# A change to a kernel

A Trainium2 kernel in raw Bass. Each change is traced through the code before it is run; then its result is given, and at the end why.

## The inputs

From the reference program:

~~~python
D_MODEL = 1024
BATCH = 1
SEQ = 256
DEPTH = 2
CTX_LEN = 256
GRID_W = 64
CONV_DIM = 512
CONV_K = 31
NA_HEADS = 8
HEAD_DIM = 64
NA_DIM = NA_HEADS * HEAD_DIM
NA_KH_MAX = 8
NA_KW = 16
ROPE_THETA = 10000.0
FFN_DIM = 2816
FFN_CONV_K = 3
N_BRANCH = 2
EPS = 1e-6
GLU_END = 2 * CONV_DIM
QKV_END = GLU_END + 3 * NA_DIM
IN_DIM = QKV_END + N_BRANCH * D_MODEL
N_MIXERS = 2
SB_HEADS = 16
SB_HEAD_DIM = D_MODEL // SB_HEADS
Q_BLOCK = 128
D_RNN = (D_MODEL * 5) // 4
LRU_BLOCKS = 10
LRU_BLOCK_W = D_RNN // LRU_BLOCKS
CONV_W = 4
LRU_C = 8.0
D_FF = ((8 * D_MODEL // 3 + 127) // 128) * 128
N_SUB = 3
MACARON_W = 0.5
N_SB_LAYERS = (DEPTH + 1) // 2
N_LRU_LAYERS = DEPTH // 2
_drawn_inputs = setup_inputs
def setup_inputs(seed=0):
    out = dict(first_inputs(seed))
    for name, value in second_inputs(seed + 1).items():
        if name != "x":
            out[name + "_2"] = value
    return out
def setup_inputs(seed=0):
    import zlib
    import numpy as np
    out = dict(_drawn_inputs(seed))
    spreads = {}
    factors = {'norm1_g': 8.0,
     'conv_dw_b': 6.096,
     'conv_ln_g': 8.0,
     'conv_ln_b': 8.0,
     'na_rpb': 8.0,
     'norm2_g': 5.443,
     'ffn_dw_b': 4.849,
     'lru_b_r_2': 7.524,
     'lru_b_i_2': 3.331,
     'final_norm_g_2': 2.803}
    for name, (base, spread) in spreads.items():
        noise = np.random.default_rng([zlib.crc32(name.encode()), seed]).standard_normal(out[name].shape)
        drawn = base * np.exp(spread * noise) if base else spread * noise
        out[name] = jnp.asarray(drawn.astype(out[name].dtype))
    for name, factor in factors.items():
        out[name] = (out[name] * factor).astype(out[name].dtype)
    return out
~~~

## The kernel

This version passes the check below. Parts that the changes do not touch are left out, as marked.

~~~python
from contextlib import ExitStack
from dataclasses import dataclass
import numpy as np
import concourse.bass as bass
from concourse import mybir
P = 128
D = 1024
T = 256
DC = D // P
GRID_W = 64
CONV_C, CONV_K = 4, 31
PAD = CONV_K // 2
UW = T + 2 * PAD + 2
HD = 64
NA_H, NA_C = 8, 4
SB_H = 16
FC = 22
FA = 12
RC = 10
LRU_SLAB = (3, 2)
# ... lines 21 to 27 stand in the diff
EPS = 1e-6
N_MOD_A, N_MOD_B = 6 * D // 256, 9 * D // 256
N_MOD = 2 * N_MOD_A + 2 * N_MOD_B
N_FIRST = 8
N_DOUBLE = N_MOD_A + 9
SERIES = 10
IDLE_MM = 28
F32 = mybir.dt.float32
F32R = mybir.dt.float32r
ALU = mybir.AluOpType
ACT = mybir.ActivationFunctionType
RADD = bass.bass_isa.ReduceOp.add
AXX = mybir.AxisListType.X
def param_columns():
    at, n = {}, 0
    sizes = []
    for l in range(2):
        sizes += [(f"b_ada{l}", 48), (f"norm1{l}", 8), (f"norm2{l}", 8), (f"conv_w{l}", CONV_C * CONV_K),
# ... lines 46 to 50 left out
        at[name] = (n, k)
# ... lines 52 to 59 left out
class Stage:
# ... lines 61 to 67 left out
    g0: int = 0
    m0: int = 0
    e0: int = 0
# ... lines 71 to 75 left out
def build(nc, a):
# ... lines 77 to 81 left out
    def norm(x, kind, l, v, need, dest="h"):
        plan.append(("norm", dict(x=x, kind=kind, l=l, v=v, need=need, dest=dest)))
    def layer_a(l, x):
# ... lines 85 to 92 left out
        stage("v", a[f"w_v{l}"], SLAB, 1, mods=int(early), arg=dict(dst="v" if rope else "vc", conv=(l, 4, 6), heads=NA_H))
        stage("gate", a[f"w_gate{l}"], SLAB, 4, mods=int(l == 0), arg=dict(l=l, ctx=x == "ctx"))
        stage("merge", a[f"w_merge{l}"], SLAB, 2, mods=1 + (l == 0))
# ... lines 96 to 99 left out
        for part in range(2):
            stage("down", a[f"w_down{l}{part}"], (FA, FC - FA)[part] * P, 4, kc=(FA, FC - FA)[part], mods=int(early),
                  arg=dict(x=x, kind="a", l=l, v=5, need=(l + 1) * N_MOD_A, part=part))
    def ffn_b(l, f, sub, mods=1):
# ... lines 104 to 106 left out
        for part in range(2):
            stage("down", a[f"w_dn{l}{f}{part}"], (FA, FC - FA)[part] * P, 4, kc=(FA, FC - FA)[part],
                  arg=dict(x="x", kind="b", l=l, v=3 * sub + 2, need=base + 12, part=part, half=True))
# ... lines 110 to 113 left out
    stage("v", a["w_v1"], SLAB, 1, arg=dict(dst="vc", conv=None, heads=NA_H))
# ... lines 115 to 136 left out
    of_kind, seen, before, n_h, n_bias, had_x = {}, {}, None, 0, 0, False
# ... lines 138 to 185 left out
    with ExitStack() as ctx:
        def sb(name, shape, dt=F32):
            return ctx.enter_context(nc.sbuf_tensor(name, shape, dt))
        def sem(name):
            return ctx.enter_context(nc.semaphore(name))
        raw = sb("raw", [P, 2, SLAB])
        w_hi = sb("w_hi", [P, 2, SLAB], F32R)
        w_lo = sb("w_lo", [P, 2, SLAB], F32R)
# ... lines 194 to 198 left out
        e_hi, e_lo = e_both[:, 0], e_both[:, 1]
# ... lines 200 to 242 left out
        pb = [ctx.enter_context(nc.psum_tensor(f"bank_pair{k}", [P, 2, 512], F32)) for k in range(2)]
        ps_t = ctx.enter_context(nc.psum_tensor("ps_t", [P, 2, 512], F32))
        ps_o = ctx.enter_context(nc.psum_tensor("ps_o", [P, 2, 512], F32))
# ... lines 246 to 256 left out
        hi_ready, lo_ready = sem("hi_ready"), sem("lo_ready")
        half_done = sem("half_done")
# ... lines 259 to 273 left out
        ln_sum, ln_centred, ln_sq, ln_var, ln_ms, ln_std = (sem(f"ln_{k}") for k in
                                                            ("sum", "centred", "sq", "var", "ms", "std"))
        ln_scaled, ln_hi, ln_lo = sem("ln_scaled"), sem("ln_hi"), sem("ln_lo")
# ... lines 277 to 279 left out
        att_t, att_tc, att_o, att_hi, att_lo = (sem(f"att_{k}") for k in ("t", "tc", "o", "hi", "lo"))
# ... lines 281 to 302 left out
        def following(s, b, p, last):
            if p == 0:
                return s, b, 1
            if last:
                return (s.nxt, 0, 0) if s.nxt is not None else None
            return s, b + 1, 0
        def after_next(s, b, p, last):
            if last:
                return (s.nxt, 0, p) if s.nxt is not None else None
            return s, b + 1, p
# ... lines 313 to 327 left out
        def _(sp):
# ... lines 329 to 338 left out
            def load(s, b, p):
                g, w = s.g0 + 2 * b + p, s.width[p] // 2
                j = b if s.kind == "lgate" else 2 * b + p
                for f in range(2):
                    wait_up(sp, lo_ready, 2 * g - 3 + f)
# ... lines 344 to 351 left out
            for what, s in plan:
                if what == "norm" and s["kind"] == "fa":
                    sp.wait_ge(att_max, NA_H * n_attn)
# ... lines 355 to 384 left out
        def _(act):
            chain = [0]
            def link(ins):
                chain[0] += 1
                ins.then_inc(act_chain, 1)
                act.wait_ge(act_chain, chain[0])
            def split_hi(nx, f):
# ... lines 392 to 395 left out
                act.wait_ge(raw_in[p][f], 16 * (s.g0 // 2) + 16 + 16 * b)
                wait_up(act, half_done, 2 * g - 3 + f)
# ... lines 398 to 438 left out
            def do_glu(s):
                def body(b, is_first, last):
                    for p in range(2):
                        g, e = s.g0 + 2 * b + p, s.e0 + 2 * b + p
                        prepare(split_hi, s, b, p, last)
                        act.wait_ge(half_done, 2 * g + 2)
                        wait_up(act, glu_mul, e - 1)
                        nc.scalar.activation(scr[:, p, 0, :], pb[p][:, 1, 0:T], ACT.Sigmoid).then_inc(glu_sig, 1)
                sweep(act, s, body)
            def do_q(s):
                r = s.arg
                def body(b, is_first, last):
                    for p in range(2):
# ... lines 452 to 454 left out
                        act.wait_ge(half_done, 2 * g + 2)
# ... lines 456 to 463 left out
            def do_v(s):
                def body(b, is_first, last):
                    for p in range(2):
# ... lines 467 to 469 left out
                        act.wait_ge(half_done, 2 * g + 2)
# ... lines 471 to 477 left out
            def do_gate(s):
                n = s.arg
                i, l, is_ctx = n["i"], n["l"], n["ctx"]
                a0, keys = NA_H * i, 256 if is_ctx else 512
                act.preload_act_table_set("natural_log_exp_and_others")
                def gate_copy(j):
                    act.wait_ge(half_done, 2 * (s.g0 + j) + 2)
                    nc.scalar.activation(gates[:, :, j, :], ps_gate[:, j % 2, :].rearrange("p (c t) -> p c t", c=2),
                                         ACT.Copy).then_inc(gate_copied, 1)
                if not is_ctx:
                    wait_up(act, att_max, a0)
                    load_bias(l, 0)
                    load_bias(l, 1)
                for h in range(NA_H + 2):
                    if h < NA_H:
# ... lines 493 to 496 left out
                        if not is_ctx:
                            act.wait_ge(att_sum, NA_H * n["n_bias"] + h + 1)
                            wait_up(act, att_t, a0 + h - 1)
                            nc.scalar.activation(att_p[:, h % 2, :, 256:512], ps_s[:, :, 256:512], ACT.Copy)\
                                .then_inc(att_cc, 1)
                        act.wait_ge(att_max, a0 + h + 1)
                        if not is_ctx and h + 2 < NA_H:
                            load_bias(l, h + 2)
                        if is_ctx:
                            wait_up(act, att_t, a0 + h - 1)
                        for t in range(2):
                            scores = ps_s[:, t, 0:keys] if is_ctx else att_p[:, h % 2, t, :]
                            ins = nc.scalar.activation(att_p[:, h % 2, t, 0:keys], scores, ACT.Exp,
                                                       bias=small[:, 4 + h % 2, t:t + 1],
                                                       accum_out=small[:, 6 + h % 2, t:t + 1])
                        ins.then_inc(att_exp, 1)
                        split_hi(after_next(s, *at), 0)
                        act.wait_ge(att_inv, a0 + h + 1)
                        for t in range(2):
                            ins = nc.scalar.activation(att_p[:, h % 2, t, 0:keys], att_p[:, h % 2, t, 0:keys], ACT.Copy,
                                                       scale=small[:, 6 + h % 2, 2 + t:3 + t])
                        ins.then_inc(att_norm, 1)
                    if h == NA_H:
                        gate_copy(h - 1)
                    if 1 <= h <= NA_H:
                        k = h - 1
                        act.wait_ge(att_t, a0 + k + 1)
                        wait_up(act, att_o, a0 + k - 1)
# ... lines 525 to 528 left out
                    if h >= 2:
                        c, t = (h - 2) // 2, (h - 2) % 2
                        act.wait_ge(att_o, a0 + h - 1)
                        nc.scalar.activation(e_hi[:, CONV_C + c, P * t:P * (t + 1)], ps_o[:, t, 0:P],
                                             ACT.Copy).then_inc(att_hi, 1)
                    if h == LN_AT:
                        for k in range(2):
                            act.wait_ge(ln_centred, 2 * i + k + 1)
                            nc.scalar.activation(ln_y[:, 2 * k:2 * k + 2, :], cy[:, 2 * k:2 * k + 2, :], ACT.Square)\
                                .then_inc(ln_sq, 1)
                    if h == LN_AT + 1:
                        act.wait_ge(ln_ms, i + 1)
                        link(nc.scalar.activation(ln_r[:, 2, :], ln_r[:, 0, :], ACT.Ln))
                        nc.scalar.activation(ln_r[:, 1, :], ln_r[:, 2, :], ACT.Exp, scale=-0.5).then_inc(ln_std, 1)
                for k in range(CONV_C):
                    act.wait_ge(ln_scaled, CONV_C * i + k + 1)
                    link(nc.scalar.activation(ln_y[:, k, :], cy[:, k, :], ACT.Silu, bias=pcol(f"ln_b{l}", k),
                                              scale=pcol(f"ln_g{l}", k)))
                    nc.scalar.activation(e_hi[:, k, :], ln_y[:, k, :], ACT.Copy).then_inc(ln_hi, 1)
# ... lines 548 to 550 left out
            def do_merge(s):
                def body(b, is_first, last):
                    for p in range(2):
                        prepare(split_hi, s, b, p, last)
                        for f in range(2):
                            k = 2 * (2 * b + p) + f
                            act.wait_ge(gm_sum, 2 * s.e0 + k + 1)
                            nc.scalar.activation(e_hi[:, 8 + k, :], scr2[:, 0, f, :], ACT.Copy).then_inc(gm_hi, 1)
# ... lines 559 to 580 left out
            def do_upa(s):
                l = s.arg["l"]
                taps, fb = pview(f"ffn_w{l}", 3), pview(f"ffn_b{l}", 1)
                def step(b, p, last, has_tail):
# ... lines 585 to 590 left out
                    act.wait_ge(half_done, 2 * g + 2)
# ... lines 592 to 596 left out
                    if has_tail:
                        act.wait_ge(up_mul, e)
                        nc.scalar.activation(e_hi[:, j - 1, :], scr[:, 1 - p, 0, :], ACT.Copy).then_inc(up_hi, 1)
# ... lines 600 to 607 left out
                nc.scalar.activation(e_hi[:, FC - 1, :], scr[:, 1, 0, :], ACT.Copy).then_inc(up_hi, 1)
            def do_upb(s):
                def step(b, p, last, has_tail):
# ... lines 611 to 613 left out
                    if has_tail:
                        act.wait_ge(upb_mul, e)
                        nc.scalar.activation(e_hi[:, j - 1, :], scr[:, 1 - p, 1, :], ACT.Copy).then_inc(upb_hi, 1)
                    act.wait_ge(half_done, 2 * g + 2)
                    nc.scalar.activation(scr[:, p, 0, :], pb[p][:, 0, 0:T], ACT.Silu).then_inc(upb_silu, 1)
# ... lines 619 to 622 left out
                act.wait_ge(upb_mul, s.e0 + FC)
                nc.scalar.activation(e_hi[:, FC - 1, :], scr[:, 1, 1, :], ACT.Copy).then_inc(upb_hi, 1)
# ... lines 625 to 646 left out
            def do_lin(s):
                w = pview("lru_w", 4)
                def step(b, p, last, has_tail):
# ... lines 650 to 652 left out
                    act.wait_ge(half_done, 2 * g + 2)
# ... lines 654 to 656 left out
                    if has_tail:
                        act.wait_ge(lin_tap, 3 * e)
                        nc.scalar.activation(e_hi[:, j - 1, :], l_x[:, j - 1, :], ACT.Copy).then_inc(lin_hi, 1)
# ... lines 660 to 664 left out
                nc.scalar.activation(e_hi[:, RC - 1, :], l_x[:, RC - 1, :], ACT.Copy).then_inc(lin_hi, 1)
# ... lines 666 to 670 left out
            def lru_roots(f):
                part = LRU_PARTS[f]
                act.wait_ge(lru_sq, part.stop)
                t = l_t[:, part.start:part.stop, :]
                nc.scalar.activation(t, t, ACT.Sqrt).then_inc(lru_root, 1)
            def lru_highs(f):
                for j in LRU_PARTS[f]:
                    act.wait_ge(lru_y, j + 1)
                    nc.scalar.activation(e_hi[:, j, :], l_gate[:, j, :], ACT.Copy).then_inc(lru_hi, 1)
            def do_lgate(s):
                def body(b, is_first, last):
                    for p in range(2):
                        prepare(split_hi, s, b, p, last)
                        act.wait_ge(half_done, 2 * (s.g0 + 2 * b + p) + 1)
                        for k, j in enumerate(gate_chunks(b, p)):
                            nc.scalar.activation(l_r[:, j, :], gate_sum(p, 0, k), ACT.Sigmoid, bias=pcol("lru_br", j))
                        act.wait_ge(half_done, 2 * (s.g0 + 2 * b + p) + 2)
# ... lines 688 to 708 left out
        def _(dve):
            chain = [0]
            def link(ins):
                chain[0] += 1
                ins.then_inc(dve_chain, 1)
                dve.wait_ge(dve_chain, chain[0])
            def split_lo(nx, f):
                if nx is None:
                    return
                s, b, p = nx
                g, w = s.g0 + 2 * b + p, s.width[p] // 2
                at = slice(HALF * f, HALF * f + w)
                dve.wait_ge(hi_ready, 2 * g + f + 1)
                nc.vector.tensor_tensor(w_lo[:, p, at], raw[:, p, HALF * f:HALF * f + w], w_hi[:, p, at].bitcast(F32),
                                        ALU.subtract).then_inc(lo_ready, 1)
# ... lines 724 to 801 left out
            def do_norm(n):
# ... lines 803 to 813 left out
                if n["dest"] != "h":
# ... lines 815 to 819 left out
                    if n["before"] is not None:
                        split_lo(late(n), 0)
# ... lines 822 to 826 left out
                for k in range(DC):
                    dve.wait_ge(hn_hi, DC * n["ih"] + k + 1)
                    nc.vector.scalar_tensor_tensor(out=h_lo[:, k, :], in0=nsq[:, k, :], scalar=cols[:, 1, k:k + 1],
                                                   in1=h_hi[:, k, :].bitcast(F32), op0=ALU.add,
                                                   op1=ALU.subtract).then_inc(hn_lo, 1)
                if n["before"] is not None:
                    split_lo(late(n), 0)
            def do_glu(s):
                pad_edges()
                def body(b, is_first, last):
                    for p in range(2):
                        j = 2 * b + p
                        prepare(split_lo, s, b, p, last)
                        dve.wait_ge(glu_sig, s.e0 + j + 1)
                        nc.vector.tensor_tensor(u_pad[:, j, PAD:PAD + T], pb[p][:, 0, 0:T], scr[:, p, 0, :], ALU.mult)\
# ... lines 842 to 844 left out
            conv_n = CONV_C * CONV_K
            def conv_piece(l, k0, i):
                n0, n1 = CONV_AT[k0:k0 + 2]
                w = pview(f"conv_w{l}", CONV_K)
                base = conv_n * i
                if k0 == 0:
                    dve.wait_ge(glu_mul, 4 * (i + 1))
                for n in range(n0, n1):
                    t, j = n // CONV_C, n % CONV_C
                    o, u = cy[:, j, :], u_pad[:, j, t:t + T]
                    if t == 0:
                        ins = nc.vector.tensor_scalar(o, u, w[:, j, 0:1], pcol(f"conv_b{l}", j), ALU.mult, ALU.add)
                    else:
                        dve.wait_ge(conv_tap, base + n - CONV_C + 1)
                        ins = nc.vector.scalar_tensor_tensor(out=o, in0=u, scalar=w[:, j, t:t + 1], in1=o,
                                                             op0=ALU.mult, op1=ALU.add)
                    ins.then_inc(conv_tap, 1)
            conv_i = [0]
            def do_q(s):
                r = s.arg
                def body(b, is_first, last):
                    for p in range(2):
                        j = 2 * (2 * b + p)
                        prepare(split_lo, s, b, p, last)
                        if r["rope"]:
                            dve.wait_ge(r_copied, s.e0 + 2 * b + p + 1)
# ... lines 871 to 876 left out
                        if r["conv"]:
                            conv_piece(r["conv"][0], r["conv"][1] + p, conv_i[0])
                        mods(s, b, p)
                sweep(dve, s, body)
            def do_v(s):
                def body(b, is_first, last):
                    for p in range(2):
                        prepare(split_lo, s, b, p, last)
                        if s.arg["conv"]:
                            conv_piece(s.arg["conv"][0], s.arg["conv"][1] + p, conv_i[0])
                        mods(s, b, p)
                sweep(dve, s, body)
                if s.arg["conv"]:
                    conv_i[0] += 1
            def do_gate(s):
# ... lines 892 to 898 stand in the diff
                            scores = ps_s[:, :, 0:keys]
                        else:
                            wait_up(dve, att_t, a0 + h - 1)
                            dve.wait_ge(bias_in[h % 2], 16 * (NA_H // 2 * n_["n_bias"] + h // 2 + 1))
# ... lines 903 to 930 stand in the diff
                        link(nc.vector.tensor_scalar(ln_r[:, 4, :], ps_o[:, 0, T:2 * T], 1.0 / width, None, ALU.mult))
                        mean = ln_r[:, 4:5, :].broadcast_to([P, 2, T])
                        for k in range(2):
                            nc.vector.tensor_tensor(cy[:, 2 * k:2 * k + 2, :], cy[:, 2 * k:2 * k + 2, :], mean,
                                                    ALU.subtract).then_inc(ln_centred, 1)
                    if h == LN_AT + 1:
# ... lines 937 to 942 stand in the diff
                        newton_rsqrt(ln_r[:, 0, :], ln_r[:, 1, :], ln_r[:, 2, :], ln_r[:, 3, :])
                        for k in range(CONV_C):
                            nc.vector.tensor_tensor(cy[:, k, :], cy[:, k, :], ln_r[:, 3, :], ALU.mult)\
# ... lines 946 to 951 stand in the diff
                        .then_inc(ln_lo, 1)
            def do_merge(s):
                def body(b, is_first, last):
                    for p in range(2):
                        j = 2 * b + p
                        g = s.g0 + j
                        prepare(split_lo, s, b, p, last)
                        for f in range(2):
                            k = 2 * j + f
                            dve.wait_ge(half_done, 2 * g + f + 1)
                            dve.wait_ge(gm_sig, s.e0 + j + 1)
                            wait_up(dve, gm_hi, 2 * s.e0 + k - 1)
                            nc.vector.tensor_tensor(scr[:, f, :, :], pb[p][:, f, :].rearrange("p (c t) -> p c t", c=2),
                                                    gates[:, :, k, :], ALU.mult).then_inc(gm_mul, 1)
                            dve.wait_ge(gm_mul, 2 * s.e0 + k + 1)
                            nc.vector.tensor_tensor(scr2[:, 0, f, :], scr[:, f, 0, :], scr[:, f, 1, :], ALU.add)\
                                .then_inc(gm_sum, 1)
                        for f in range(2):
                            k = 2 * j + f
                            dve.wait_ge(gm_hi, 2 * s.e0 + k + 1)
                            nc.vector.tensor_tensor(e_lo[:, 8 + k, :], scr2[:, 0, f, :], e_hi[:, 8 + k, :].bitcast(F32),
                                                    ALU.subtract).then_inc(gm_lo, 1)
# ... lines 974 to 985 left out
            def do_out(s):
# ... lines 987 to 989 left out
                def body(b, is_first, last):
                    for p in range(2):
                        g = s.g0 + 2 * b + p
                        urgent = last and p == 1 and s.norm_i is not None
                        if urgent:
                            split_lo(following(s, b, p, last), 1)
                            norm_columns(norms[s.norm_i])
                        else:
                            prepare(split_lo, s, b, p, last)
# ... lines 999 to 1002 left out
                        dve.wait_ge(half_done, 2 * g + 2)
                        for q in range(2):
                            k = 2 * (2 * b + p) + q
                            nc.vector.scalar_tensor_tensor(out=x[:, k, :], in0=pb[p][:, q, 0:T],
# ... lines 1007 to 1010 left out
            def do_down(s):
                r = s.arg
                x = res[r["x"]]
                if r["part"] != 1:
                    gate_columns(r, s.x0)
                gate = cols[:, 2, :].unsqueeze(2)
                def body(b, is_first, last):
                    for p in range(2):
                        j = 2 * b + p
                        urgent = last and p == 1 and s.norm_i is not None
                        if urgent:
                            split_lo(following(s, b, p, last), 1)
                            norm_columns(norms[s.norm_i])
                        else:
                            prepare(split_lo, s, b, p, last)
                        dve.wait_ge(half_done, 2 * (s.g0 + j) + 2)
                        if r["part"] == 1:
                            dve.wait_ge(updated, s.x0 - 8 + j + 1)
                        nc.vector.scalar_tensor_tensor(out=x[:, j, :], in0=pb[p][:, 0, 0:T], scalar=gate[:, j, :],
# ... lines 1030 to 1147 left out
            def lru_scan(f):
                part = LRU_PARTS[f]
                at = slice(part.start, part.stop)
                dve.wait_ge(lru_root, f + 1)
                link(nc.vector.tensor_tensor(l_i[:, at, :], l_i[:, at, :], l_t[:, at, :], ALU.mult))
                for j in part:
                    ins = nc.vector.tensor_tensor_scan(l_x[:, j, :], l_r[:, j, :], l_i[:, j, :], 0.0,
                                                       ALU.mult, ALU.add)
                link(ins)
                for j in part:
                    nc.vector.tensor_tensor(l_gate[:, j, :], l_gate[:, j, :], l_x[:, j, :], ALU.mult)\
                        .then_inc(lru_y, 1)
            def lru_lows(f):
                for j in LRU_PARTS[f]:
                    dve.wait_ge(lru_hi, j + 1)
                    nc.vector.tensor_tensor(e_lo[:, j, :], l_gate[:, j, :], e_hi[:, j, :].bitcast(F32), ALU.subtract)\
# ... lines 1164 to 1167 left out
            def do_lgate(s):
                def body(b, is_first, last):
                    for p in range(2):
                        prepare(split_lo, s, b, p, last)
# ... lines 1172 to 1187 left out
            kinds = {"glu": do_glu, "q": do_q, "qr": do_q, "v": do_v, "gate": do_gate, "merge": do_merge, "out": do_out, "down": do_down,
# ... lines 1189 to 1193 left out
        def _(pe):
# ... lines 1195 to 1197 left out
            def mm3(out, l, r, start, stop):
                nc.tensor.matmul(out, l[0], r[0], start=start, stop=False)
                nc.tensor.matmul(out, l[0], r[1], start=False, stop=False)
                return nc.tensor.matmul(out, l[1], r[0], start=False, stop=stop)
# ... lines 1202 to 1204 left out
            def freed(s, b, p):
                j = 2 * b + p
                return {"glu": lambda: (glu_mul, s.e0 + j + 1), "q": lambda: (q_copied, s.e0 + j + 1),
                        "qr": lambda: (r_copied, s.e0 + j + 1), "v": lambda: (v_copied, s.e0 + j + 1),
                        "gate": lambda: (gate_copied, s.e0 + j + 1), "merge": lambda: (gm_mul, 2 * (s.e0 + j + 1)),
                        "out": lambda: (updated, s.x0 + 2 * j + 2), "down": lambda: (updated, s.x0 + j + 1),
                        "upa": lambda: (up_tap, 4 * (s.e0 + j + 1)), "upb": lambda: (upb_mul, s.e0 + j + 1),
                        "lin": lambda: (lin_tap, 3 * (j + 1)), "lgate": lambda: (lru_gates, gate_chunks(b, p).stop)}[s.kind]()
            def chunks(s, b, p, f):
                part = (s.arg or {}).get("part") if isinstance(s.arg, dict) else None
                if s.kind == "merge":
                    return [(e_hi[:, k, :], e_lo[:, k, :]) for k in range(DC)]
                if s.kind == "out":
                    at = 8 if s.arg["kind"] == "a" else 0
                    return [(e_hi[:, at + k, :], e_lo[:, at + k, :]) for k in range(DC)]
                if s.kind == "down":
                    at, n = FA if part == 1 else 0, s.kc // 2
                    return [(e_hi[:, at + k, :], e_lo[:, at + k, :]) for k in range(n * f, n * (f + 1))]
                if s.kind == "lgate":
# ... lines 1224 to 1231 stand in the diff
                if s.kind == "down" and p == 0 and is_first:
                    part = s.arg["part"]
                    if part < 2:
                        pe.wait_ge(up_lo if s.arg["kind"] == "a" else upb_lo, up_done[id(s)] + (FA if part == 0 else FC))
                if s.kind == "lgate":
                    pe.wait_ge(lin_lo, gate_chunks(b, p).stop)
            after_lru = next(s for what, s in plan if what == "slabs" and s.kind == "down" and s.arg["part"] == 2)
            gm_done, up_done, had, prior = {}, {}, {}, {}
            before = None
            for what, s in plan:
                if what == "slabs":
                    gm_done[id(s)] = 2 * had.get("merge", 0)
                    up_done[id(s)] = had.get("upa" if isinstance(s.arg, dict) and s.arg.get("kind") == "a" else "upb",
                                             0) - FC
                    had[s.kind] = s.e0 + 2 * s.bodies
                    prior[id(s)] = before
                    before = s
            def free_banks(s, b, p, is_first):
                if not is_first:
                    pe.wait_ge(*freed(s, b - 1, p))
                elif prior[id(s)] is not None:
                    q = prior[id(s)]
                    pe.wait_ge(*freed(q, q.bodies - 1, 1 if q.kind == "gate" else p))
            def half(s, b, p, f, is_first):
                g = s.g0 + 2 * b + p
                pe.wait_ge(lo_ready, 2 * g + f + 1)
                if s.kind == "v":
                    for k in range(4 * f, 4 * f + 4):
                        for t in range(2):
                            x = [h[:, k, t * P:(t + 1) * P] for h in (h_hi, h_lo)]
                            w = [v[:, p, 256 * k:256 * (k + 1)] for v in (w_hi, w_lo)]
                            ins = mm3(pb[p][:, t, 0:256], x, w, k == 0, k == DC - 1)
                else:
                    xs = chunks(s, b, p, f)
# ... lines 1266 to 1273 stand in the diff
                            pe.wait_ge(lru_lo, n * f + k + 1)
                        c = HALF * f + P * k
                        if s.kind == "merge":
                            o, start, stop = pb[p][:, f, T * (k // 4):T * (k // 4 + 1)], k % 4 == 0, k % 4 == 3
                        elif s.kind == "lgate":
                            o, start, stop = gate_sum(p, f, k), True, True
                        elif s.kind == "gate":
                            o, start, stop = ps_gate[:, p, T * f:T * (f + 1)], k == 0, k == n - 1
                        else:
                            o = pb[p][:, 0 if one else f, 0:T]
                            start, stop = k == 0 and not (one and f), k == n - 1 and not (one and not f)
                        ins = mm3(o, (w_hi[:, p, c:c + P], w_lo[:, p, c:c + P]), x, start, stop)
                ins.then_inc(half_done, 1)
            def slab_after_norm(s):
                ih = s.after["ih"]
                pe.wait_ge(lo_ready, 2 * s.g0 + 2)
                for k in range(DC):
                    pe.wait_ge(hn_hi, DC * ih + k + 1)
                    for f in range(2):
                        c = HALF * f + P * k
                        nc.tensor.matmul(pb[0][:, f, 0:T], w_hi[:, 0, c:c + P], h_hi[:, k, :], start=k == 0, stop=False)
                        nc.tensor.matmul(pb[0][:, f, 0:T], w_lo[:, 0, c:c + P], h_hi[:, k, :], start=False, stop=False)
                for k in range(DC):
                    pe.wait_ge(hn_lo, DC * ih + k + 1)
                    for f in range(2):
                        c = HALF * f + P * k
                        ins = nc.tensor.matmul(pb[0][:, f, 0:T], w_hi[:, 0, c:c + P], h_lo[:, k, :], start=False,
# ... lines 1301 to 1306 stand in the diff
                        operands_ready(s, b, p, is_first)
# ... lines 1308 to 1313 stand in the diff
                sweep(pe, s, body)
            def do_norm(n):
                if n["fused"]:
                    pe.wait_ge(sq_added, ADDS * (n["fused_i"] + 1))
                    sum_squares(n["i"], 0, True, False)
                    sum_squares(n["i"], DC - 2, False, False)
                    ins = sum_squares(n["i"], DC - 1, False, True)
                else:
                    for k in range(DC):
                        ins = sum_squares(n["i"], k, k == 0, k == DC - 1)
                ins.then_inc(sum_ready, 1)
                if n["dest"] != "y":
                    for k in range(IDLE_MM):
                        nc.tensor.matmul(ps_o[:, 1, 0:T], idle[:, 0:P], idle[:], start=True, stop=True)
            def do_gate(s):
                n_ = s.arg
                i, is_ctx, a0 = n_["i"], n_["ctx"], NA_H * n_["i"]
# ... lines 1331 to 1335 left out
                for h in range(NA_H + 2):
                    if h < NA_H:
                        wait_up(pe, att_exp if is_ctx else att_max, a0 + h)
                        c, t = h // 2, h % 2
                        for n_k, name in enumerate(("kc",) if is_ctx else ("k", "kc")):
                            for hd in range(2):
                                r = HD * hd
                                ins = nc.tensor.matmul(ps_s[:, hd, T * n_k:T * (n_k + 1)],
                                                       dst["q"][r:r + HD, c, t * P:(t + 1) * P],
                                                       dst[name][r:r + HD, c, :], start=True, stop=True)
                        ins.then_inc(att_s, 1)
# ... lines 1347 to 1349 left out
                    if 1 <= h <= NA_H:
                        k = h - 1
                        pe.wait_ge(att_norm, a0 + k + 1)
                        wait_up(pe, att_tc, a0 + k)
                        for hd in range(2):
                            for q in range(nk):
                                ins = nc.tensor.transpose(ps_t[:, hd, q * P:(q + 1) * P],
                                                          att_p[:, k % 2, hd, q * P:(q + 1) * P], table("ident"))
                        ins.then_inc(att_t, 1)
                    if h == LN_AT:
                        pe.wait_ge(conv_tap, CONV_C * CONV_K * (i + 1))
                        for k in range(CONV_C):
                            ins = nc.tensor.matmul(ps_o[:, 0, T:2 * T], ones, cy[:, k, :], start=k == 0,
                                                   stop=k == CONV_C - 1)
                        ins.then_inc(ln_sum, 1)
                    if h == LN_AT + 1:
                        for k in range(CONV_C):
                            pe.wait_ge(ln_sq, 2 * i + k // 2 + 1)
                            ins = nc.tensor.matmul(ps_o[:, 1, T:2 * T], ones, ln_y[:, k, :], start=k == 0,
                                                   stop=k == CONV_C - 1)
                        ins.then_inc(ln_var, 1)
                    if h < NA_H:
                        half(s, h // 2, h % 2, 1, h < 2)
                    if h >= 2:
# ... lines 1374 to 1379 stand in the diff
                                v = dst["vc"][:, q, at] if is_ctx else \
                                    (dst["v"][:, q, at] if q < 2 else dst["vc"][:, q - 2, at])
                                ins = nc.tensor.matmul(ps_o[HD * hd:HD * (hd + 1), t, 0:P], v,
                                                       att_pt[:, t, q, hd * P:(hd + 1) * P],
                                                       start=q == 0, stop=q == nk - 1)
                        ins.then_inc(att_o, 1)
            def do_stick(n):
                pe.wait_ge(q_copied, n["had"]["q"])
                pe.wait_ge(v_copied, n["had"]["v"])
                for h in range(SB_H + 2):
                    if h < SB_H:
                        wait_up(pe, st_sp, 3 * (h - 1))
                        c, r = h // 2, HD * (h % 2)
                        q, k_ = dst["sbq"][r:r + HD, c, :], dst["sbk"][r:r + HD, c, :]
                        nc.tensor.matmul(pb[0][:, h % 2, 0:256], k_[:, 0:P], q, start=True, stop=True)
                        nc.tensor.matmul(pb[0][:, h % 2, 256:384], k_[:, P:T], q[:, P:T], start=True, stop=True)\
                            .then_inc(st_z, 1)
                    if 1 <= h <= SB_H:
# ... lines 1398 to 1400 left out
                        w, o = sb_z[:, k % 2, 0, :], pb[1][:, k % 2, :]
# ... lines 1402 to 1406 left out
                    if h >= 2:
# ... lines 1408 to 1413 left out
                        o = ps_o[r:r + HD, k % 2, :]
# ... lines 1415 to 1418 left out
            for what, s in plan:
                if what == "slabs":
                    (do_gate if s.kind == "gate" else do_slabs)(s)
                elif what != "lru":
                    {"norm": do_norm, "stick": do_stick}[what](s)
    return nc
def _pack(w, order, group):
    k, n = w.shape[0] // P, w.shape[1] // P
    t = w.reshape(k, P, n, P).transpose(2, 1, 0, 3)[np.asarray(order)]
    t = t.reshape(len(order) // group, group, P, k * P).transpose(0, 2, 1, 3)
    return np.ascontiguousarray(t.reshape(len(order) // group, P, group * k * P))
def _pack_wide(w):
    k, n = w.shape[0] // P, w.shape[1] // 256
    return np.ascontiguousarray(w.reshape(k, P, n, 256).transpose(2, 1, 0, 3).reshape(n, P, k * 256))
def _pack_rows(w):
    return np.ascontiguousarray(w.T.reshape(-1, 2, P, w.shape[0]).transpose(0, 2, 1, 3).reshape(-1, P, 2 * w.shape[0]))
# ... lines 1435 to 1440 left out
def _fmajor(x):
    return np.ascontiguousarray(x.T.reshape(DC, P, T).transpose(1, 0, 2))
def _tables():
    t = np.zeros((P, NTAB), np.float32)
    def put(name, v):
        at, n = TCOL[name]
        t[:, at:at + n] = v
    put("ident", np.eye(P))
    put("ones", 1.0)
    s = np.arange(P)
    put("ntri", -(s[:, None] >= s[None, :]).astype(np.float32))
    put("nones", -1.0)
    half = HD // 2
    freq = (np.float32(10000.0) ** (-np.arange(0, half, 2, dtype=np.float32) / np.float32(half))).astype(np.float32)
    tok = np.arange(T)
    pos = np.stack([tok // GRID_W, tok % GRID_W]).astype(np.float32)
    f = np.arange(P) % HD
    ang = pos[f // half] * freq[f % (half // 2)][:, None]
    put("cos", np.cos(ang))
    put("sin", np.sin(ang) * np.where(f % half < half // 2, -1.0, 1.0)[:, None])
    return t
def _masks():
    q = np.concatenate([np.arange(T), np.arange(P)])
    keep = (np.arange(P)[:, None] < q[None, :]).astype(np.float32)
    return np.concatenate([keep, np.where(keep > 0, 0.0, -1e30).astype(np.float32)], 1)
# ... lines 1466 to 1478 left out
        at, n = PCOL[name]
# ... lines 1480 to 1522 left out
    for p, at in enumerate((slice(0, LRU_SLAB[0]), slice(LRU_SLAB[0], None))):
# ... lines 1524 to 1546 left out
~~~

## The check

Each version is built for the chip and then run in the instruction-level simulator with its race detector on. The run must end, and the outputs must be finite and agree with the reference within bounds. A version can fail by a data race, a semaphore race, a deadlock, NaN or inf, wrong values, a read of memory that it has not written, or a refusal by the build. The simulator fills memory that was never written with NaN and refuses most reads of bytes that still belong to an earlier tile.

## Change 1, to the kernel above

~~~diff
--- before.py
+++ after.py
@@ -21,7 +21,7 @@
 LRU_PARTS = (range(0, 6), range(6, RC))
 SLAB = 16 * P
 CONV_SLAB = 10
-CONV_AT = np.cumsum([0] + [CONV_SLAB] * 6 + [8] + [3, 8] * 4 + [8]).tolist() + [CONV_K * CONV_C]
+CONV_AT = np.cumsum([0] + [CONV_SLAB] * 6 + [2, 4, 4] * 2 + [2, 4, 5] * 4).tolist()
 ADDS = DC - 3
 LN_AT = 6
 HALF = SLAB // 2
@@ -892,7 +892,13 @@
                 n_ = s.arg
                 i, l, is_ctx = n_["i"], n_["l"], n_["ctx"]
                 a0, keys, width = NA_H * i, 256 if is_ctx else 512, CONV_C * P
-                for h in range(NA_H + 2):
+                def head_lo(k):
+                    c, t = k // 2, k % 2
+                    at = slice(P * t, P * (t + 1))
+                    dve.wait_ge(att_hi, a0 + k + 1)
+                    nc.vector.tensor_tensor(e_lo[:, CONV_C + c, at], ps_o[:, t, 0:P], e_hi[:, CONV_C + c, at].bitcast(F32),
+                                            ALU.subtract).then_inc(att_lo, 1)
+                for h in range(NA_H + 1):
                     if h < NA_H:
                         dve.wait_ge(att_s, a0 + h + 1)
                         if is_ctx:
@@ -903,28 +909,23 @@
                             nc.vector.tensor_tensor(att_p[:, h % 2, :, 0:256], ps_s[:, :, 0:256], bias[:, h % 2, :, :],
                                                     ALU.add).then_inc(att_sum, 1)
                             scores = att_p[:, h % 2, :, :]
-                        if 1 <= h < LN_AT:
-                            conv_piece(l, 2 * h + 5, i)
+                        if h < LN_AT:
+                            conv_piece(l, 3 * h + 6, i)
+                        if h >= 3:
+                            head_lo(h - 3)
                         if not is_ctx:
                             dve.wait_ge(att_sum, NA_H * n_["n_bias"] + h + 1)
                             dve.wait_ge(att_cc, NA_H * n_["n_bias"] + h + 1)
                         link(nc.vector.tensor_reduce(small[:, 4 + h % 2, 2:4], scores, AXX, ALU.max))
                         nc.vector.tensor_scalar(small[:, 4 + h % 2, 0:2], small[:, 4 + h % 2, 2:4], -1.0, None,
                                                 ALU.mult).then_inc(att_max, 1)
-                    if h < LN_AT:
-                        conv_piece(l, 2 * h + 6, i)
-                    if h < NA_H:
                         at = (h // 2, h % 2, h // 2 == s.bodies - 1)
-                        split_lo(following(s, *at), 1)
+                        if h < LN_AT:
+                            conv_piece(l, 3 * h + 7, i)
+                        else:
+                            split_lo(following(s, *at), 1)
                         dve.wait_ge(att_exp, a0 + h + 1)
                         nc.vector.reciprocal(small[:, 6 + h % 2, 2:4], small[:, 6 + h % 2, 0:2]).then_inc(att_inv, 1)
-                        split_lo(after_next(s, *at), 0)
-                    if h >= 2:
-                        c, t = (h - 2) // 2, (h - 2) % 2
-                        at = slice(P * t, P * (t + 1))
-                        dve.wait_ge(att_hi, a0 + h - 1)
-                        nc.vector.tensor_tensor(e_lo[:, CONV_C + c, at], ps_o[:, t, 0:P],
-                                                e_hi[:, CONV_C + c, at].bitcast(F32), ALU.subtract).then_inc(att_lo, 1)
                     if h == LN_AT:
                         dve.wait_ge(ln_sum, i + 1)
                         dve.wait_ge(conv_tap, conv_n * (i + 1))
@@ -937,6 +938,13 @@
                         dve.wait_ge(ln_var, i + 1)
                         nc.vector.tensor_scalar(ln_r[:, 0, :], ps_o[:, 1, T:2 * T], 1.0 / width, EPS, ALU.mult, ALU.add)\
                             .then_inc(ln_ms, 1)
+                    if h < NA_H:
+                        if h < LN_AT:
+                            split_lo(following(s, *at), 1)
+                            conv_piece(l, 3 * h + 8, i)
+                        split_lo(after_next(s, *at), 0)
+                    if h == NA_H:
+                        head_lo(NA_H - 3)
                     if h == LN_AT + 2:
                         dve.wait_ge(ln_std, i + 1)
                         dve.wait_ge(ln_centred, 2 * (i + 1))
@@ -946,6 +954,8 @@
                                 .then_inc(ln_scaled, 1)
                     if h < NA_H:
                         mods(s, h // 2, h % 2)
+                for k in (NA_H - 2, NA_H - 1):
+                    head_lo(k)
                 for k in range(CONV_C):
                     dve.wait_ge(ln_hi, CONV_C * i + k + 1)
                     nc.vector.tensor_tensor(e_lo[:, k, :], ln_y[:, k, :], e_hi[:, k, :].bitcast(F32), ALU.subtract)\
@@ -1224,8 +1234,6 @@
                     return [(e_hi[:, j, :], e_lo[:, j, :]) for j in gate_chunks(b, p)]
                 return [(h_hi[:, k, :], h_lo[:, k, :]) for k in range(DC)]
             def operands_ready(s, b, p, is_first):
-                if s.kind == "merge" and p == 0 and is_first:
-                    pe.wait_ge(ln_lo, s.e0 + 4)
                 if s.kind == "out" and p == 0 and is_first:
                     if s.arg["kind"] == "b":
                         pe.wait_ge(st_lo, SB_H)
@@ -1266,8 +1274,6 @@
                     n, one = len(xs), s.kind == "down"
                     for k, x in enumerate(xs):
                         if is_first and p == 0 and f == 0:
-                            if s.kind == "merge" and k == 4:
-                                pe.wait_ge(att_lo, NA_H * (s.e0 // 4 + 1))
                             if s.kind == "out" and s.arg["kind"] == "a":
                                 pe.wait_ge(gm_lo, gm_done[id(s)] - DC + k + 1)
                         if s is after_lru and is_first and p == 0:
@@ -1301,6 +1307,20 @@
                                                stop=k == DC - 1)
                         if k == DC - 1:
                             ins.then_inc(half_done, 1)
+            def merge_first(s):
+                def part(f, first_k):
+                    for k in range(first_k, first_k + 4):
+                        c = HALF * f + P * k
+                        ins = mm3(pb[0][:, f, T * (k // 4):T * (k // 4 + 1)], (w_hi[:, 0, c:c + P], w_lo[:, 0, c:c + P]),
+                                  (e_hi[:, k, :], e_lo[:, k, :]), k % 4 == 0, k % 4 == 3)
+                    return ins
+                pe.wait_ge(lo_ready, 2 * s.g0 + 2)
+                pe.wait_ge(att_lo, NA_H * (s.e0 // 4 + 1))
+                for f in range(2):
+                    part(f, 4)
+                pe.wait_ge(ln_lo, s.e0 + 4)
+                for f in range(2):
+                    part(f, 0).then_inc(half_done, 1)
             def do_slabs(s):
                 def body(b, is_first, last):
                     for p in range(2):
@@ -1308,6 +1328,8 @@
                         free_banks(s, b, p, is_first)
                         if s.after is not None and is_first and p == 0:
                             slab_after_norm(s)
+                        elif s.kind == "merge" and is_first and p == 0:
+                            merge_first(s)
                         else:
                             for f in range(2):
                                 half(s, b, p, f, is_first)
@@ -1374,6 +1396,10 @@
                         c, t = (h - 2) // 2, (h - 2) % 2
                         pe.wait_ge(att_tc, a0 + h - 1)
                         wait_up(pe, att_lo, a0 + h - 3)
+                        if h == LN_AT:
+                            pe.wait_ge(ln_centred, 2 * i + 1)
+                        if h == LN_AT + 1:
+                            pe.wait_ge(ln_ms, i + 1)
                         for q in range(nk):
                             for hd in range(2):
                                 at = slice(HD * (2 * c + hd), HD * (2 * c + hd + 1))
~~~

### Trace

1. Hunks in order.
- `CONV_AT`: boundaries of the conv pieces (`cy`, `conv_tap`).
- DVE `do_gate`: `head_lo(k)` replaces the inline subtraction (`ps_o` bank k%2, `e_lo`, `att_lo`) and runs one iteration later; the loop shortens to NA_H+1 trips; pieces become 3h+6, 3h+7, 3h+8; for h<6 `split_lo(following)` moves behind `att_inv`, and `split_lo(after_next)` moves behind the LN blocks.
- DVE tail: `head_lo(6)` and `head_lo(7)` after the loop.
- PE: `ln_lo` and `att_lo` waits leave `operands_ready` and `half`; `merge_first` takes them over (`pb[0]`, `w_hi`/`w_lo` p=0, `half_done`).
- PE `do_gate`: waits on `ln_centred` at h=6 and `ln_ms` at h=7 before the value matmuls into `ps_o`.

2. Pieces. New sums: six tens give 60; `[2, 4, 4] * 2` gives 80; `[2, 4, 5] * 4` gives 124. That is 24 pieces over 25 boundaries. The q and v stages use low pieces, the v stage 4 and 5, with unchanged bounds. Gate h=0 uses 6,7,8; h=3 uses 15,16,17; h=5 uses 21,22,23. All 124 taps are covered once, in order. Each later tap still waits `conv_tap >= base + n - 3`, an earlier tap of the same stream. Closed.

3. Name `at`. In DVE `do_gate` the tuple is set inside `if h < NA_H`, and the later `split_lo(following(s, *at), 1)` is under the same condition. The slice named `at` is local to `head_lo`. Closed.

4. Split order. Are lo halves still in sequence? Iteration h gives slab h+1 half 1, then slab h+2 half 0, so `lo_ready` counts in the old order, also for h=6 and 7. PE `half(s, h//2, h%2, 1)` needs 2g+2, made at DVE iteration h-1. Overwriting `w_lo` is guarded through `hi_ready`, whose producer waits `half_done, 2 * g - 3 + f`: for slab h+2 half 0 that is 2h+1, the end of half (h,0). The load waits `lo_ready, 2 * g - 3 + f`, also an older half. The lines holding ACT's split of the following slab (493-496) are left out, but its wait is for half (h-1,1), needing a lo half from DVE iteration h-2.

5. Does the later `head_lo` close a cycle? At DVE h=3, `head_lo(0)` waits `att_hi` 1, from ACT h=2 after `att_o` 1, from PE h=2. PE there needs `att_tc` 1 and no `att_lo`. At h=5, `head_lo(2)` needs `att_hi` 3, from ACT h=4, from PE h=4, whose `wait_up(pe, att_lo, a0 + h - 3)` is 1, made at DVE h=3. In general PE h needs head h-4, given at DVE h-1. No cycle.

6. LN trips.
- PE h=6: `conv_tap` 124 comes from DVE h=5; mean matmul, `ln_sum`; half 1 needs lo of slab 6 from DVE h=5; then the new wait `ln_centred` 2i+1.
- DVE h=6 needs `att_s` 7, `att_hi` 4 (PE h=5), `att_exp` 7, then `ln_sum`. None needs PE's value matmul of h=6. `ln_centred` fires.
- ACT h=6 takes `att_o` 5 after that, then squares, `ln_sq`.
- PE h=7: `ln_sq`, variance matmul, `ln_var`, half 1 with lo from DVE h=6, `att_lo` 4 from `head_lo(3)` at DVE h=6, then `ln_ms`.
- DVE h=7: `att_hi` 5 from ACT h=6, `att_max`, the slab-8 half-1 split (guarded by half (6,1)), `att_exp`, `ln_var`, `ln_ms`. It waits on nothing behind PE's new wait.
- DVE h=8: `head_lo(5)` waits `att_hi` 6 (ACT h=7, after PE h=7), then `ln_std`, which ACT h=7 issues last.
- PE h=8 needs `att_lo` 5 (DVE h=7), PE h=9 needs 6 (DVE h=8). The tail waits `att_hi` 7 and 8, from ACT h=8 and 9, before ACT waits on `ln_scaled`. No hang.

7. Does `ps_o` collide? Each t is one 2 KiB bank, and the Trainium skill's PSUM page makes any two engines on one bank and quadrant a collision even at disjoint columns.
- Bank 0: lo of head 2 is read at DVE h=5, before that iteration's `att_max` and last `conv_tap`; VectorE's queue is strict FIFO, and `link(...)` waits for a later DVE result before `att_max` is issued. PE's mean matmul follows both (in the ctx case `att_exp` 6 follows `att_max` 6).
- The mean read precedes `ln_centred`: it is linked, and the subtraction carries the increment. Head 4's matmul now waits for that; formerly its DVE consumer came before the mean read, so the new wait replaces an order that the move removed.
- ACT's read of head 4 follows `att_o` 5, hence also the mean read.
- Bank 1: lo of head 3 is at DVE h=6 before `att_max` 7, which PE's h=7 score wait covers; the variance read carries `ln_ms`, and head 5 waits for it.
- Heads 6 and 7 wait `att_lo` 5 and 6, lo of heads 4 and 5. A DVE read of head h-3 and an ACT read of head h-2 use opposite banks; head h-1 cannot be written until lo of h-3 is done.
Closed by `pe.wait_ge(ln_centred, 2 * i + 1)` and `pe.wait_ge(ln_ms, i + 1)`.

8. Accumulation bits. The mean group is complete before head 4's `start=q == 0` clears bits in bank 0, and the variance group likewise in bank 1. Only bits are cleared, not data, and the data has been read by then. Closed.

9. `merge_first` values. `half` for merge writes `pb[p][:, f, T * (k // 4):...]` with start at k%4==0. The new order is k=4..7 for f=0 and 1, then k=0..3. Group 4..7 is closed when k=0 starts in the same bank; its columns 256:512 keep their data. Weight columns `HALF * f + P * k` match. The same products are summed within each group.

10. `merge_first` waits. `lo_ready` 2g0+2 covers both halves, made at DVE gate h=7. `att_lo` is 8(i+1) with e0=4i, `ln_lo` is 4i+4: both totals are reached in DVE `do_gate`, before `do_merge`. `att_lo` follows `att_hi`, so `e_hi` and `e_lo` 4..7 exist; `ln_lo` covers 0..3. ACT and DVE write chunks 0..3 while PE reads 4..7: disjoint bytes.
- `half_done` rises once per f. After the first, DVE reads `pb[0][:, 0]` while PE touches only `pb[0][:, 1]`: another bank. The w halves of p=0 are rewritten after 2g0+1 for f=0 and 2g0+2 for f=1, after both parts of each.
- `free_banks` precedes the call and waits for the gate's last `gate_copied`. The aliasing lines of `ps_gate` and `ps_s` are left out; the last score readers are ordered anyway by `att_norm` 8, which PE takes at gate h=8.

11. Do the removed waits leave another reader exposed? The merge's first slab always enters `merge_first`, since only a slab with `s.after` set goes elsewhere, and a merge follows a gate, not a norm. Later merge slabs follow on PE after those waits. Closed.

12. Weighing. The riskiest new access is head 4's matmul into `ps_o[:, 0]` beside DVE's mean read of the same bank, and it is closed by the `ln_centred` wait; head 5 is closed by `ln_ms`. No cycle, wrong index or uncovered read was found. Remaining doubt is in left-out lines such as 493-496 and 1347-1349. The forecast is a pass.

Verdict before the run: it passes the check (chance of passing: 88 in 100).

### Result

The version passed the check. It also gave the right result on a Trainium2 chip.

## Why change 1 passed

A near version deadlocked:

~~~text
DeadlockException: Deadlock detected!
simulate(): machine quiescent with 44 timeline(s) still parked — deadlock:
  core 0 I-14442: parked on SemWait { wait: SyncWait { sync_type: semaphore, id: 147, ant_name: Some("conv_tap"), wait_mode: sem_ge_imm, wait_value: Some(124), wait_reg: None }, receive_overhead_ns: 29 }
  core 0 I-180: parked on SemWait { wait: SyncWait { sync_type: semaphore, id: 105, ant_name: Some("lo_ready"), wait_mode: sem_ge_imm, wait_value: Some(37), wait_reg: None }, receive_overhead_ns: 0 }
  core 0 I-2436: parked on SemWait { wait: SyncWait { sync_type: semaphore, id: 168, ant_name: Some("att_o"), wait_mode: sem_ge
~~~

From that version to this one:

~~~diff
--- before.py
+++ after.py
@@ -22,5 +22,5 @@
 SLAB = 16 * P
 CONV_SLAB = 10
-CONV_AT = np.cumsum([0] + [CONV_SLAB] * 6 + [2, 4, 4] * 6).tolist()
+CONV_AT = np.cumsum([0] + [CONV_SLAB] * 6 + [2, 4, 4] * 2 + [2, 4, 5] * 4).tolist()
 ADDS = DC - 3
 LN_AT = 6
~~~

`CONV_AT` could most easily have broken. The gate loop now asks for pieces `3 * h + 6`, `3 * h + 7` and `3 * h + 8` for h below 6, so 24 pieces must end at exactly `CONV_K * CONV_C`, 124 taps. `[2, 4, 4] * 2 + [2, 4, 5] * 4` gives 60 + 20 + 44 = 124. The near version's `[2, 4, 4] * 6` gives 60 + 60 = 120 over the same 24 pieces, so no index fails and four taps are never issued.

Each tap adds one to `conv_tap`. PE at `LN_AT` waits `CONV_C * CONV_K * (i + 1)`, which is 124 for i = 0. The message shows a wait on `conv_tap` for 124. It is likely PE's, because VectorE's own wait stands behind `dve.wait_ge(ln_sum, i + 1)`, which PE feeds only after this wait. The parked `att_o` wait is likely ScalarE's, downstream of PE. The `lo_ready` 37 wait is likely a load held up behind the same stall. The deciding rule, that a wait needs as many increments as it names, comes from the code and the message.

The later `head_lo` also left the LN reads of `ps_o` beside new head writes. `pe.wait_ge(ln_centred, 2 * i + 1)` and `pe.wait_ge(ln_ms, i + 1)` order those. A version without them was not run.

The trace in hindsight. The forecast was right. Step 2 decided it: 60, 80, 124, with 24 pieces over 25 boundaries, each covered once. That is exactly the sum the near version missed by four. Steps 5 and 6 recount correctly: `head_lo(0)` needs `att_hi` 1, PE at h = 7 needs `att_lo` 4, and PE at h = 9 needs 6. Step 7 gives the right reason for the two new PE waits. Steps 4 and 10 touched left-out lines: ScalarE's split of the following slab, and the aliasing of `ps_gate` and `ps_s`. Step 12 also left 1347-1349 open. The pass settles for the simulator that these caused no failure, and the separate chip run gave the right result.

To carry over. When a hand-written table of piece sizes for a split loop is changed, sum it and compare the total with the semaphore count that a consumer waits for, besides checking that every piece index exists.
